# A change to a kernel

A Trainium2 kernel in raw Bass. Each change is traced through the code before it is run; then its result is given, and at the end why.

## The inputs

From the reference program:

~~~python
D_MODEL = 1024
BATCH = 1
SEQ = 256
DEPTH = 1
MEM_LEN = 256
N_MIXERS = 4
GROUP_WIDTH = D_MODEL // N_MIXERS
N_HEADS = 4
HEAD_DIM = GROUP_WIDTH // N_HEADS
GLA_KEY_DIM = HEAD_DIM // 2
GLA_LOWRANK = 16
GLA_GATE_NORM = 16.0
GDN_CONV = 4
CHUNK = 64
ROPE_BASE = 10000.0
XATTN_HEADS = 4
XATTN_HEAD_DIM = D_MODEL // XATTN_HEADS
D_FF = 2816
FFN_CONV = 3
EPS = 1e-6
IN_SPLITS = (
    GROUP_WIDTH, GROUP_WIDTH, GROUP_WIDTH, GROUP_WIDTH,
    GROUP_WIDTH, GROUP_WIDTH, GROUP_WIDTH, N_HEADS, N_HEADS, GROUP_WIDTH,
    N_HEADS * GLA_KEY_DIM, N_HEADS * GLA_KEY_DIM, GROUP_WIDTH, GLA_LOWRANK, GROUP_WIDTH,
    GROUP_WIDTH, GROUP_WIDTH, GROUP_WIDTH, GROUP_WIDTH,
)
IN_WIDTH = sum(IN_SPLITS)
DEPTH_2 = 2
GRID_W = 64
CTX_LEN = 256
D_FF_2 = 2752
N_MOD = 9
D_FOURIER = D_MODEL // 2
FOURIER_CH = 128
FOURIER_GROUPS = D_FOURIER // FOURIER_CH
D_SGU = D_MODEL // 2
SGU_CH = 128
SGU_GROUPS = D_SGU // SGU_CH
CHUNK_2 = 128
HEAD_DIM_2 = 128
N_KV_HEADS = 2
def setup_inputs(seed=0):
    out = dict(first_inputs(seed))
    for name, value in second_inputs(seed + 1).items():
        if name != "x":
            out[name + "_2"] = value
    return out
def setup_inputs(seed=0):
    import zlib
    import numpy as np
    out = dict(_drawn_inputs(seed))
    spreads = {}
    factors = {'gdn_norm_w': 8.0,
     'gla_gk_bias': 8.0,
     'gla_norm_w': 8.0,
     'hgrn_norm_w': 8.0,
     'xattn_norm_w': 8.0,
     'mem_norm_w': 8.0,
     'ffn_norm_w': 3.953,
     'final_norm_w': 2.733,
     'ctx_2': 3.536,
     'g_ffn1_2': 5.278,
     'g_mix_2': 4.672,
     'g_ffn2_2': 5.176,
     'g_v_2': 8.0,
     'b_s_2': 8.0,
     'g_q_2': 8.0,
     'g_k_2': 8.0}
    for name, (base, spread) in spreads.items():
        noise = np.random.default_rng([zlib.crc32(name.encode()), seed]).standard_normal(out[name].shape)
        drawn = base * np.exp(spread * noise) if base else spread * noise
        out[name] = __import__('jax').numpy.asarray(drawn.astype(out[name].dtype))
    for name, factor in factors.items():
        out[name] = (out[name] * factor).astype(out[name].dtype)
    return out
~~~

## The kernel

This version passes the check below. Parts that the changes do not touch are left out, as marked.

~~~python
from contextlib import ExitStack
import numpy as np
import concourse.bass as bass
from concourse import mybir
F32 = mybir.dt.float32
F32R = mybir.dt.float32r
I32 = mybir.dt.int32
ACT = mybir.ActivationFunctionType
ALU = mybir.AluOpType
AX_X = mybir.AxisListType.X
P = 128
T = 256
D = 1024
KT = D // P
SLOTS = 3
CHUNK = 2048
EPS = 1e-6
HEADS = 4
HD = 64
FF_TILES = 22
HALF = FF_TILES // 2
# ... lines 22 to 24 left out
TWO_PI_A = 6.28125
TWO_PI_B = 0.0019353071693331003
RQ, RK, BQ, BK, BV, CQ, DQ, CK, DF, RV, CV, DI, RG, BG, CG, DG = 0, 2, 4, 6, 8, 10, 11, 13, 14, 16, 18, 20, 22, 24, 26, 28
# ... lines 28 to 37 stand in the diff
        return self.size
    def src_at(self, c):
        if self.packed_last is not None and c == self.n - 1:
            return self.packed_last
        return self.dram[c]
class Step:
    def __init__(self, job, c):
        self.job, self.c = job, c
        self.g = job.base + c
        self.slot = self.g % SLOTS
        self.bank = 2 * self.slot
def steps(job):
    return [Step(job, c) for c in range(job.n)]
def build(nc, io, plan):
# ... lines 52 to 64 stand in the diff
        loads += [("mod", m) for m in range(mods_before, mods_before + count)]
        mods_before += count
    assert mods_before == MOD_CHUNKS
    place = {load: at for at, load in enumerate(loads)}
    with ExitStack() as ctx:
        def sb(name, shape, dt=F32, scope=ctx):
            return scope.enter_context(nc.sbuf_tensor(name, shape, dt))
        def sem(name):
            return ctx.enter_context(nc.semaphore(name))
        psum = ctx.enter_context(nc.psum_tensor("psum", [P, 8, 512], F32))
# ... lines 75 to 77 left out
        xc = sb("xc", [P, KT, 2 * T])
        xn_hi = sb("xn_hi", [P, KT, 2 * T], F32R)
        xn_lo = sb("xn_lo", [P, KT, 2 * T], F32R)
        small = sb("small", [P, io["small"].shape[1]])
# ... lines 82 to 85 left out
        work = sb("work", [P, 8192])
        nrm = work[:, 0:KT * 2 * T].rearrange("p (k t) -> p k t", k=KT)
        rstd = sb("rstd", [P, 2 * T])
        mean = sb("mean", [P, 2 * T])
        mods = sb("mods", [P, 144, 2])
        gains = sb("gains", [P, 6, KT])
        scales = sb("scales", [P, 6, KT, 2])
# ... lines 93 to 96 left out
        X = slice(0, T)
        C = slice(T, 2 * T)
        XC = slice(0, 2 * T)
        cols = io["cols"]
        def col(name, k=0):
            return small[:, cols[name] + k:cols[name] + k + 1]
# ... lines 103 to 108 left out
        evacuated = sem("evacuated")
# ... lines 110 to 116 left out
        def load(sp, at):
# ... lines 118 to 124 left out
            size = sizes[n] if kind == "main" else CHUNK
            src = sources[n] if kind == "main" else io["mod"][n]
            sp.dma_start(raw[:, at % SLOTS, 0:size], src).then_inc(raw_landed[at % SLOTS], 16)
        def split_hi(act, g):
            if g >= total:
                return
            slot, size = g % SLOTS, sizes[g]
# ... lines 132 to 135 left out
        def split_lo(dve, g):
            if g >= total:
                return
            slot, size = g % SLOTS, sizes[g]
# ... lines 140 to 145 left out
        def bank_free(pe, s):
            if s.g >= SLOTS:
                pe.wait_ge(evacuated, s.g + 1 - SLOTS)
        def three_passes(pe, out, lhs, rhs, first, last, group=False):
# ... lines 150 to 153 left out
        def pe_feature_major(pe, job, act_hi, act_lo, span, n_tiles=2, k_tiles=KT, before_k=None, after_chunk=None):
            for s in steps(job):
                bank_free(pe, s)
                pe.wait_ge(lo_ready, s.g + 1)
                for k in range(k_tiles):
                    if before_k is not None:
                        before_k(s, k)
                    for n in range(1 if packed(s) else n_tiles):
                        w = slice((n * k_tiles + k) * P, (n * k_tiles + k + 1) * P)
                        mm = three_passes(pe, psum[:, s.bank + n, 0:span.stop - span.start],
# ... lines 164 to 169 stand in the diff
            for s in steps(job):
                bank_free(pe, s)
                pe.wait_ge(lo_ready, s.g + 1)
                for tt in range((span.stop - span.start) // P):
# ... lines 174 to 183 left out
        n_sq, n_added, n_sum, n_mean, n_guess, n_rstd, n_scaled, n_hi, n_lo = [sem(x) for x in (
            "norm_squares", "norm_squares_added", "norm_sums", "norm_mean", "norm_guess", "norm_rstd", "norm_scaled", "norm_hi", "norm_lo")]
        class Norm:
            made, scaled, split, squared, added = 0, 0, 0, 0, 0
            def __init__(self, span, scale, shift=None, out=None, tiles=1, direct=None, pool_low=False):
# ... lines 189 to 202 left out
            def act_squares(self, act):
                for k in range(0, KT, self.tiles):
                    act.activation(nrm[:, k:k + self.tiles, 0:self.w], xc[:, k:k + self.tiles, self.span], ACT.Square).then_inc(n_sq, 1)
            def act_squares_after(self, act):
                def evac(s):
                    k = s.c * self.tiles
                    tile = slice(k, k + self.tiles)
                    act.wait_ge(evacuated, s.g + 1)
                    act.activation(nrm[:, tile, 0:self.w], xc[:, tile, self.span], ACT.Square).then_inc(n_sq, 1)
                return evac
            def pool(self, pool):
                for k in range(1, KT - self.direct):
                    pool.wait_ge(n_sq, self.squared_base + k // self.tiles + 1)
                    if k > 1 or self.added_base:
                        pool.wait_ge(n_added, self.added_base + k - 1)
                    pool.tensor_tensor(nrm[:, 0, 0:self.w], nrm[:, 0, 0:self.w], nrm[:, k, 0:self.w], ALU.add).then_inc(n_added, 1)
            def pe(self, pe):
                pe.wait_ge(n_added, self.added_base + KT - self.direct - 1)
                pe.matmul(psum[:, 6, 0:self.w], ones[:, :], nrm[:, 0, 0:self.w], start=True, stop=False)
                for k in range(KT - self.direct, KT):
                    pe.wait_ge(n_sq, self.squared_base + k // self.tiles + 1)
                    mm = pe.matmul(psum[:, 6, 0:self.w], ones[:, :], nrm[:, k, 0:self.w], start=False, stop=(k == KT - 1))
                mm.then_inc(n_sum, 1)
            def act_rest(self, act):
                self.act_guess(act)
                if self.out is None:
                    self.act_high(act, range(KT))
            def act_guess(self, act):
                act.activation(col("tables", self.j), col("freq"), ACT.Abs_reciprocal_sqrt)
                act.wait_ge(n_mean, self.j + 1)
                act.activation(rstd[:, 0:self.w], mean[:, 0:self.w], ACT.Abs_reciprocal_sqrt).then_inc(n_guess, 1)
            def act_high(self, act, tiles):
                for k in tiles:
                    act.wait_ge(n_scaled, self.scaled_base + (k + 1) * self.halves)
                    for h in range(self.halves):
                        t, o = slice(h * T, (h + 1) * T), slice(self.span.start + h * T, self.span.start + (h + 1) * T)
# ... lines 239 to 245 stand in the diff
            def dve_stats(self, dve):
                m, r, j3 = mean[:, 0:self.w], rstd[:, 0:self.w], 3 * self.j
                tmp = work[:, 7168:7168 + self.w]
                dve.wait_ge(n_sum, self.j + 1)
                dve.tensor_scalar(m, psum[:, 6, 0:self.w], 1.0 / D, EPS, ALU.mult, ALU.add).then_inc(n_mean, 1)
                dve.wait_ge(n_guess, self.j + 1)
                dve.scalar_tensor_tensor(tmp, r, -0.5, r, ALU.mult, ALU.mult).then_inc(n_rstd, 1)
                dve.wait_ge(n_rstd, j3 + 1)
                dve.tensor_tensor(tmp, tmp, m, ALU.mult).then_inc(n_rstd, 1)
                dve.wait_ge(n_rstd, j3 + 2)
# ... lines 256 to 285 stand in the diff
                def before_k(s, k):
                    if s.c == 0:
# ... lines 288 to 304 left out
        stage_sem = {name: sem(name) for name in AT}
        tensor = nc.tensor
        class order:
            def __init__(self, eng, name):
                self.eng, self.name, self.n = eng, name, 0
# ... lines 310 to 424 left out
        gcol, bcol, gam = (small[:, cols[x]:cols[x] + 8].rearrange("p (n h) -> p n h", n=2) for x in ("gcol", "bcol", "gam"))
        tailc = small[:, cols["tailc"]:cols["tailc"] + 4]
# ... lines 427 to 436 left out
        def newton(dve, o, y, v, tmp, result=None):
# ... lines 438 to 873 left out
        ctx_in = sem("ctx_in")
        post_hi, post_lo = sem("mixed_hi"), sem("mixed_lo")
        OSQ = [area(at, 2, T) for at in (768, 1792, 3072, 4608)]
        OSUM = [area(at, 2, T) for at in (1280, 0, 3584, 5120)]
        OTMP = [area(at, 2, T) for at in (2304, 2304, 4096, 5632)]
# ... lines 879 to 928 left out
        class Attention:
            units, heads_before = 0, 0
            def __init__(self, heads, parts, keys, q, k, v, scales=None, ready=None):
                self.heads, self.parts, self.keys, self.q, self.k, self.v = heads, parts, keys, q, k, v
                self.scale, self.scales, self.ready = (parts * P) ** -0.5, scales, ready
                self.u0, self.h0 = Attention.units, Attention.heads_before
                Attention.units += 2 * heads
                Attention.heads_before += heads
# ... lines 937 to 971 left out
            def act(self, act):
# ... lines 973 to 983 left out
                for u in range(2 * self.heads):
# ... lines 985 to 987 left out
                    scale = self.scale if self.scales is None else self.scales[:, u:u + 1]
                    act.activation(PROB[u % 2][:, 0:self.keys], psum[:, SCORES[u % 3], 0:self.keys], ACT.Exp, scale=scale,
                                   bias=at_col[:, u % 2:u % 2 + 1], accum_out=at_col[:, 2 + u % 2:3 + u % 2]).then_inc(at_exp, 1)
# ... lines 991 to 996 left out
            def dve(self, dve):
# ... lines 998 to 1003 left out
                def row_max(u):
                    dve.wait_ge(at_scores, self.u0 + u + 1)
                    top, bias = at_col[:, 4 + u % 2:5 + u % 2], at_col[:, u % 2:u % 2 + 1]
# ... lines 1007 to 1026 left out
        def win_pe(pe, job, c, before_k=None, midway=None):
# ... lines 1028 to 1030 left out
            n_tiles = 1 if job == "w_in_small" else 2
# ... lines 1032 to 1049 left out
        def run_act(act, job, evac, splits=True, counts=False):
            for s in steps(job):
                if splits:
                    split_hi(act, s.g + 2)
                if counts:
                    act.wait_ge(evacuated, job.base)
                if evac is not None:
                    evac(s)
        def run_dve(dve, job, evac, splits=True):
            for s in steps(job):
                last = s.c == job.n - 1
                if splits and not last:
                    split_lo(dve, s.g + 2)
                if evac is not None:
                    dve.wait_ge(evacuated, job.base)
                    evac(s)
                if splits and last:
                    split_lo(dve, s.g + 2)
        def pairs_of(s, dst, w=2):
            return dst[:, s.c * w:s.c * w + w, :]
        def act_copy_to(act, dst, func=ACT.Copy, w=T):
            def evac(s):
                act.wait_ge(chunk_done, s.g + 1)
                act.activation(pairs_of(s, dst), psum[:, s.bank:s.bank + 2, 0:w], func).then_inc(evacuated, 1)
            return evac
        def act_tokens_to(act, dst, func=ACT.Copy):
            tiles = dst.shape[1]
            def evac(s):
                act.wait_ge(chunk_done, s.g + 1)
                at = s.c * 256
                out = dst[:, :, at:at + 256]
                got = psum[:, s.bank:s.bank + 2, :].rearrange("p b (n f) -> p (b n) f", f=256)[:, 0:tiles, :]
                act.activation(out, got, func).then_inc(evacuated, 1)
            return evac
        def dve_add_gated(dve, tiles, gate, halves):
            def evac(s):
                dve.wait_ge(chunk_done, s.g + 1)
                for n in range(tiles):
                    k = s.c * tiles + n
                    tile = slice(k, k + 1)
                    for h in range(halves):
                        t = slice(h * T, (h + 1) * T)
                        x, got = xc[:, tile, t], psum[:, s.bank + n:s.bank + n + 1, t]
                        if gate is None:
                            mm = dve.tensor_tensor(x, x, got, ALU.add)
                        else:
                            mm = dve.scalar_tensor_tensor(x, got, gate[:, tile, h], x, ALU.mult, ALU.add)
                mm.then_inc(evacuated, 1)
            return evac
        ff_gate, ff_hi, ff_lo, ff_conv, ff_tap = (sem(x) for x in (
# ... lines 1100 to 1102 left out
        h_hi = sb("h_hi", [P, HALF, 2 * T], F32R, scope=later)
        h_lo = sb("h_lo", [P, HALF, 2 * T], F32R, scope=later)
# ... lines 1105 to 1107 left out
        class Feed:
            chunks = 0
            def __init__(self, name, norm, w, gate, conv=None):
# ... lines 1111 to 1117 stand in the diff
                    base = self.bases[half]
                    up, down = jobs[f"{self.name}_up{half}"], jobs[f"{self.name}_down{half}"]
                    norm_k = self.norm.ready_at_first(pe)
                    pe_feature_major(pe, up, xn_hi, xn_lo, slice(0, self.w), before_k=norm_k if half == 0 else None)
                    if half and late is not None:
                        late()
# ... lines 1124 to 1131 stand in the diff
                        b = fbuf[s.slot]
                        n = s.c + base
                        r = slice(0, HD if packed(s) else P)
# ... lines 1135 to 1139 left out
                        else:
                            k = s.c + half * HALF
                            for i in range(2):
                                tap = col("ff_conv2", k + i * FF_TILES)
                                act.activation(b[:, i, 0:T], psum[:, s.bank + i, 0:T], ACT.Copy, scale=tap).then_inc(ff_tap, 1)
                            split_hi(act, s.g + 2)
                            act.wait_ge(ff_conv, n * 4 + 2)
                            act.activation(b[:, 0, 0:T], b[:, 0, 0:T], ACT.Silu).then_inc(ff_gate, 1)
# ... lines 1148 to 1156 stand in the diff
                    base, job = self.bases[half], jobs[f"{self.name}_up{half}"]
                    def evac(s):
                        b = fbuf[s.slot]
                        n = s.c + base
                        if self.conv is not None:
                            k = s.c + half * HALF
                            for i in range(2):
                                dve.wait_ge(ff_tap, n * 2 + (i + 1))
                                for back in (1, 2):
# ... lines 1166 to 1169 left out
                                    dve.scalar_tensor_tensor(b[:, i, back:T], psum[:, s.bank + i, 0:T - back], tap, b[:, i, back:T],
                                                             ALU.mult, ALU.add).then_inc(ff_conv, 1)
# ... lines 1172 to 1180 left out
                        dve.tensor_tensor(b[r, 1, 0:self.w], b[r, 0, 0:self.w], up[up_r], ALU.mult).then_inc(evacuated, 1)
                        if self.conv is not None:
                            split_lo(dve, s.g + 2)
# ... lines 1184 to 1194 stand in the diff
                        r = slice(0, HD if packed(s) else P)
                        lo = h_lo[r, s.c:s.c + 1, 0:self.w]
                        hi = h_hi[r, s.c:s.c + 1, 0:self.w]
                        pool.tensor_tensor(lo, b[r, 1:2, 0:self.w], hi.bitcast(F32), ALU.subtract).then_inc(ff_lo, 1)
# ... lines 1199 to 1203 left out
        def mods_pe(pe, n):
# ... lines 1205 to 1221 left out
        def mod_turn(pe):
            groups_turned[0] += 1
            pe.wait_ge(mod_rows, groups_turned[0])
            for n in range(2):
                mm = pe.matmul(psum[:, 7, 256 + 32 * n:288 + 32 * n], mrow[:, n * P:(n + 1) * P], row_sums[:, :], start=True, stop=True)
            mm.then_inc(mod_turned, 1)
        def mod_rows_out(dve):
            groups_rows[0] += 1
            dve.wait_ge(mod_used, 4 * MOD_GROUP * groups_rows[0])
            if groups_rows[0] > 1:
                dve.wait_ge(mod_turned, groups_rows[0] - 1)
            dve.tensor_copy(mrow[:, :], psum[:, 7, 0:256]).then_inc(mod_rows, 1)
        def mod_columns(dve):
# ... lines 1235 to 1244 left out
            dve.scalar_tensor_tensor(scales[:, ln, :, :], mods[:, at + 8:at + 16, :], 1.0,
                                     gains[:, ln, :].unsqueeze(2).to_broadcast([P, KT, 2]), ALU.add, ALU.mult).then_inc(mod_scaled, 1)
            if ln % 3 != 1:
                dve.tensor_scalar(mods[:, at + 16:at + 24, :], mods[:, at + 16:at + 24, :], 0.5, None, ALU.mult).then_inc(mod_scaled, 1)
                dve.wait_ge(mod_scaled, 2 * ln + 2 - (ln + 1) // 3)
            else:
                dve.wait_ge(mod_scaled, 2 * ln + 1 - ln // 3)
# ... lines 1252 to 1257 stand in the diff
        later.close()
        l0 = ExitStack()
# ... lines 1260 to 1270 left out
        vsq = work[:, 5120:7168].rearrange("p (n f) -> p n f", f=P)
        vst = work[:, 7168:7184]
        vst2, vst3 = work[:, 7184:7200], work[:, 7200:7216]
# ... lines 1274 to 1281 stand in the diff
            pe.wait_ge(l0_tables_in, 16 * len(L0_TABLES))
            def channels(j):
# ... lines 1284 to 1301 left out
            pe.wait_ge(g_dve, 8)
            for tt in range(4):
# ... lines 1304 to 1310 stand in the diff
                    pe.wait_ge(o_lo, max(1, k // 2))
            pe_feature_major(pe, jobs["ab_out"], xn_hi, xn_lo, XC, before_k=branches_k)
        def branch_act(act, norm, then):
            norm.act_rest(act)
            for name in L0_TABLES:
                act.dma_start(L0_TABLES[name][:], io[name]).then_inc(l0_tables_in, 16)
# ... lines 1317 to 1327 left out
            act.activation(xn_hi[:, 0:4, :], o_t[:, 0:4, :], ACT.Copy).then_inc(o_hi, 1)
            for i in range(2):
                act.wait_ge(g_dve, 10 + 2 * i)
# ... lines 1331 to 1339 stand in the diff
                nonlocal n
                n += 1
# ... lines 1342 to 1344 left out
            dve.wait_ge(evacuated, jobs["ab_v"].base + 2)
# ... lines 1346 to 1360 left out
            def low(i, k):
                dve.wait_ge(o_hi, i + 1)
                dve.tensor_tensor(xn_lo[:, k, :], o_t[:, k, :], xn_hi[:, k, :].bitcast(F32), ALU.subtract).then_inc(o_lo, 1)
# ... lines 1364 to 1378 left out
        v2 = sb("v2", [P, 4, T], scope=l1)
        ax_cos, ax_sin = sb("ax_cos", [P, T], scope=l1), sb("ax_sin", [P, T], scope=l1)
        ax_in, r_sq, r_sum, r_mean, r_guess, r_dve, r_unit, r_turned, r_done = (sem(x) for x in (
            "axial_in", "keys_squares", "keys_sums", "keys_mean_squares", "keys_guess", "keys_dve", "keys_unit", "qk_turned", "qk_rotated"))
        s_sq, s_sum, s_mean, s_guess, s_dve = (sem(x) for x in (
# ... lines 1384 to 1389 left out
        k_all = qk12[:, 8:12, :].rearrange("p (h w) t -> p h (w t)", w=2)
        first = Norm(X, lambda k, h: col("mix_norm_w", k), direct=5)
# ... lines 1392 to 1399 stand in the diff
        feed0 = Feed("ffn", ffn, T, None, conv=True)
        feed1 = Feed("a1", n20, 2 * T, gate_of(0))
        feed2 = Feed("a2", n22, 2 * T, gate_of(2))
        feed3 = Feed("b1", n23, 2 * T, gate_of(3))
        feed4 = Feed("b2", n25, T, gate_of(5))
        k1, v1, q1 = z[:, 0:8, :], z[:, 8:16, :].rearrange("p (n a) t -> p n (a t)", n=2), z[:, 16:24, :]
        att1 = Attention(4, 2, T, lambda h, i: q1[:, 2 * h + i, :], lambda h, i: k1[:, 2 * h + i, :], lambda h, j: v1[:, j, h * T:(h + 1) * T])
        att2 = Attention(8, 1, 2 * T, lambda h, i: qk12[:, h, :], lambda h, i: k_all[:, h // 4, :], lambda h, j: v2[:, j, (h // 4) * P:(h // 4 + 1) * P],
                         q_scale, lambda pe, h: pe.wait_ge(r_done, 2 + h // 2))
        START = dict(small=small, ident=ident, ones=ones, rot=rot, row_sums=row_sums, gains=gains, b_mod=b_mod, c_in=c_in)
        residual_in, mem_in, out_in, set_up = sem("residual_in"), sem("mem_in"), sem("out_stored"), sem("constants_set")
        block = ctx.enter_context(nc.Block())
        @block.sync
        def _(sp):
            sp.dma_start(xc[:, :, X], io["x"]).then_inc(residual_in, 16)
            for name in START:
                sp.dma_start(START[name][:], io[name]).then_inc(start_in, 16)
            for at in range(len(loads)):
                load(sp, at)
                if at == SLOTS - 1:
                    sp.dma_start(xc[:, :, C], io["mem"]).then_inc(mem_in, 16)
# ... lines 1421 to 1426 left out
        def _(pe):
# ... lines 1428 to 1511 left out
            pe_feature_major(pe, jobs["w_out"], xn_hi, xn_lo, X, before_k=mixed_k)
            mod_turn(pe)
# ... lines 1514 to 1547 stand in the diff
                pe.matmul(bank(6), rot[:, :], kx, start=True, stop=True).then_inc(r_turned, 1)
            def turn_queries(n):
                pe.wait_ge(evacuated, jobs["q2"].base + n + 1)
# ... lines 1551 to 1574 left out
                        mm = pe.matmul(psum[:, 7, u:u + 1], qk_tmp[:, u // 2, u % 2 * P:u % 2 * P + P], ones[:, 0:1], start=True, stop=True)
                    mm.then_inc(s_sum, 1)
            pe_feature_major(pe, jobs["q2"], xn_hi, xn_lo, X, after_chunk=beside_queries)
# ... lines 1578 to 1584 stand in the diff
            n25.pe(pe)
            feed4.pe(pe)
            last.pe(pe)
        @block.scalar
        def _(act):
# ... lines 1590 to 1596 left out
            act.wait_ge(n_lo, first.split_base + KT)
# ... lines 1598 to 1663 left out
            act.dma_start(xc[:, :, C], io["ctx"]).then_inc(ctx_in, 16)
# ... lines 1665 to 1673 left out
            cross.act_rest(act)
            run_act(act, jobs["wv"], act_tokens_to(act, v1), counts=True)
            run_act(act, jobs["wq"], act_copy_to(act, q1), counts=True)
# ... lines 1677 to 1695 stand in the diff
            def keys(s):
                act.wait_ge(chunk_done, s.g + 1)
                act.activation(k_all, psum[:, s.bank:s.bank + 2, :], ACT.Copy).then_inc(evacuated, 1)
            run_act(act, jobs["k2"], keys, counts=True)
            act.wait_ge(evacuated, jobs["k2"].base + 1)
            act.activation(keys_tmp, keys4, ACT.Square).then_inc(r_sq, 1)
            def queries(s):
# ... lines 1703 to 1707 left out
                act.activation(pairs_of(s, qk_tmp), got, ACT.Square).then_inc(s_sq, 1)
                act.activation(pairs_of(s, qk12), got, ACT.Copy, scale=col("g_q")).then_inc(evacuated, 1)
            run_act(act, jobs["q2"], queries, counts=True)
            def values(s):
                act.wait_ge(s_mean, 1)
                act.activation(q_scale, q_mean, ACT.Abs_reciprocal_sqrt).then_inc(s_guess, 1)
                act_tokens_to(act, v2)(s)
            run_act(act, jobs["v2"], values, counts=True)
# ... lines 1716 to 1722 stand in the diff
            dve.memset(zeros[:, :], 0.0).then_inc(set_up, 1)
            dve.memset(c_pad[:, :, :], 0.0).then_inc(set_up, 1)
# ... lines 1725 to 1821 left out
            run_dve(dve, jobs["wv"], None)
            run_dve(dve, jobs["wq"], None)
# ... lines 1824 to 1839 stand in the diff
            run_dve(dve, jobs["k2"], None)
            n = 0
            def o(ins):
# ... lines 1843 to 1846 left out
            def turned(x, b, at):
# ... lines 1848 to 1851 left out
                dve.tensor_tensor(x, x, turn_tmp, ALU.add).then_inc(r_done, 1)
                dve.wait_ge(r_done, at)
            def queries(s):
                if s.c == 0:
                    dve.wait_ge(r_sum, 1)
                    dve.tensor_scalar(k_mean, psum[:, 6:8, :].rearrange("p b (n t) -> p (b n) t", t=T), 1.0 / P, EPS, ALU.mult, ALU.add).then_inc(r_mean, 1)
# ... lines 1858 to 1881 left out
            dve.scalar_tensor_tensor(q_scale, q_tmp, 1.5, q_scale, ALU.add, ALU.mult).then_inc(s_dve, 1)
# ... lines 1883 to 1893 left out
        def _(pool):
            first.pool(pool)
            memory.pool(pool)
            memory.pool_lows(pool)
            gated_pool_first(pool)
# ... lines 1899 to 1906 stand in the diff
            n22.pool(pool)
            feed2.pool(pool)
            n23.pool(pool)
# ... lines 1910 to 1959 left out
def tiles_fm(w, n_tiles=2):
# ... lines 1961 to 1971 left out
def down(w):
# ... lines 1973 to 1976 left out
def kernel(**inp):
# ... lines 1978 to 1981 left out
    arrays, io = {}, {}
    def give(name, a):
        a = np.ascontiguousarray(a)
        arrays[f"in_{name}"] = a
        io[name] = nc.dram_tensor(f"in_{name}", a.shape, mybir.dt.from_np(a.dtype), kind="ExternalInput").ap()
# ... lines 1987 to 2005 left out
    give("w_in_g", tiles_fm(np.concatenate([part[n] for n in "rg bg cg dg".split()], 1)))
# ... lines 2007 to 2012 left out
    give("w_out", tiles_fm(inp["w_out"][0]))
    give("wk", tiles_fm(inp["xattn_wk"][0]))
    give("wv", tiles_tm(inp["xattn_wv"][0]))
    give("wq", tiles_fm(inp["xattn_wq"][0]))
    give("wo", tiles_fm(inp["xattn_wo"][0]))
# ... lines 2018 to 2024 left out
        for half in range(2):
# ... lines 2026 to 2032 left out
    give("ab_a", tiles_fm(ab[:, 0:512]))
    give("ab_u", tiles_fm(ab[:, 512:1024]))
    give("ab_v", tiles_tm(ab[:, 1024:1536]))
    give("ab_out", tiles_fm(inp["w_out_ab_2"][0]))
# ... lines 2037 to 2039 left out
    give("v2", tiles_tm(qkv[:, 1280:1536]))
    give("wo2", tiles_fm(inp["w_o_2"][0]))
# ... lines 2042 to 2047 left out
    blocks, cols, width = [], {}, 0
# ... lines 2049 to 2053 left out
        cols[name] = width
# ... lines 2055 to 2073 left out
            for tile in range(2):
                head_gain[i * HD:(i + 1) * HD, 2 + 2 * j + tile] = inp[name][0]
# ... lines 2076 to 2082 stand in the diff
    io["out"] = nc.dram_tensor("out", (P, KT, T), F32, kind="ExternalOutput").ap()
    full, dn = CHUNK, HALF * P
    plan = [("w_in_r", 3, full), ("w_in_d", 3, full), ("w_in_small", 1, full // 2), ("w_in_b", 5, full), ("w_in_g", 4, full)]
    plan += [(name, 4, full) for name in ("w_out", "wk", "wv", "wq", "wo")]
    def feed(name):
        jobs = []
        for half in range(2):
# ... lines 2090 to 2098 left out
~~~

## The check

Each version is built for the chip and then run in the instruction-level simulator with its race detector on. The run must end, and the outputs must be finite and agree with the reference within bounds. A version can fail by a data race, a semaphore race, a deadlock, NaN or inf, wrong values, a read of memory that it has not written, or a refusal by the build. The simulator fills memory that was never written with NaN and refuses most reads of bytes that still belong to an earlier tile.

## Change 1, to the kernel above

~~~diff
--- before.py
+++ after.py
@@ -28,10 +28,29 @@
 Z_TILES = 30
 MOD_CHUNKS, MOD_GROUP = 72, 12
 C_AT = 2 * MOD_GROUP - 2
-MODS_DURING = dict(w_out=12, wv=3, wq=3, wo=3, ffn_up0=3, ffn_down1=3, a1_up0=9, ab_a=3, ab_out=4, a2_up0=5, a2_down1=3, b1_up0=5, b1_up1=4, wo2=12)
+MODS_BEHIND = {
+    "w_in_g": {3: (12, 2)},
+    "wk": {3: (1, 1)},
+    "wq": {3: (3, 1)},
+    "wo": {3: (3, 1)},
+    "ffn_down1": {7: (4, 1)},
+    "a1_up0": {1: (1, 1)},
+    "a1_up1": {2: (1, 1), 4: (1, 1), 6: (1, 1), 8: (1, 1)},
+    "a1_down1": {0: (1, 1), 1: (1, 1), 3: (1, 1), 5: (1, 1), 7: (4, 1)},
+    "ab_v": {1: (3, 1)},
+    "ab_out": {3: (4, 1)},
+    "a2_up0": {c: (1, 1) for c in (1, 3, 5, 7, 9)},
+    "a2_down1": {7: (4, 1)},
+    "b1_up0": {c: (1, 1) for c in (1, 3, 5, 7, 9)},
+    "b1_down0": {1: (1, 1), 3: (1, 1), 5: (1, 1)},
+    "b1_down1": {7: (4, 1)},
+    "v2": {0: (8, 2)},
+}
+def mods_behind(name, c):
+    return MODS_BEHIND.get(name, {}).get(c, (0, 1))[0]
 class Job:
-    def __init__(self, base, n, size, dram, packed_last=None):
-        self.base, self.n, self.size, self.dram, self.packed_last = base, n, size, dram, packed_last
+    def __init__(self, name, base, n, size, dram, packed_last=None):
+        self.name, self.base, self.n, self.size, self.dram, self.packed_last = name, base, n, size, dram, packed_last
     def size_at(self, c):
         if self.packed_last is not None and c == self.n - 1:
             return self.size // 2
@@ -52,13 +71,13 @@
     jobs = {}
     sizes, sources = [], []
     for name, n, size, dram in plan:
-        job = jobs[name] = Job(len(sizes), n, size, dram, io.get(f"{name}_last"))
+        job = jobs[name] = Job(name, len(sizes), n, size, dram, io.get(f"{name}_last"))
         sizes += [job.size_at(c) for c in range(n)]
         sources += [job.src_at(c) for c in range(n)]
     total = len(sizes)
     loads = []
     mods_before = 0
-    mods_after = {jobs[name].base + 1: count for name, count in MODS_DURING.items()}
+    mods_after = {jobs[name].base + c + ahead: count for name, behind in MODS_BEHIND.items() for c, (count, ahead) in behind.items()}
     for g in range(total):
         loads.append(("main", g))
         count = mods_after.get(g, 0)
@@ -164,6 +183,8 @@
                                           (w_hi[:, s.slot, w], w_lo[:, s.slot, w]),
                                           (act_hi[:, k, span], act_lo[:, k, span]), k == 0, k == k_tiles - 1)
                 mm.then_inc(chunk_done, 1)
+                if s.c + 1 < job.n:
+                    mods_pe(pe, mods_behind(job.name, s.c))
                 if after_chunk is not None:
                     after_chunk(s.c)
         def pe_token_major(pe, job, span, after_tile=None):
@@ -239,7 +260,7 @@
                         if self.shift is None:
                             act.activation(xn_hi[:, k, o], nrm[:, k, t], ACT.Copy).then_inc(n_hi, 1)
                         else:
-                            act.activation(xn_hi[:, k, o], nrm[:, k, t], ACT.Identity, bias=self.shift(k, h)).then_inc(n_hi, 1)
+                            act.activation(xn_hi[:, k, o], self.dst(k, t), ACT.Identity, bias=self.shift(k, h)).then_inc(n_hi, 1)
             def dve(self, dve):
                 self.dve_stats(dve)
                 self.dve_scaled(dve, range(KT))
@@ -256,30 +277,33 @@
                 dve.scalar_tensor_tensor(r, tmp, 1.5, r, ALU.add, ALU.mult).then_inc(n_rstd, 1)
                 dve.wait_ge(n_rstd, j3 + 3)
             def dve_scaled(self, dve, tiles):
+                for k in tiles:
+                    self.dve_scale(dve, k)
+                    if self.out is None and k and not self.pool_low:
+                        self.dve_low(dve, k - 1)
+                if self.out is None and not self.pool_low:
+                    self.dve_low(dve, KT - 1)
+            def dve_scale(self, dve, k):
                 r = rstd[:, 0:self.w]
-                def low(k):
-                    dve.wait_ge(n_hi, self.split_base + (k + 1) * self.halves)
-                    for h in range(self.halves):
-                        t, o = slice(h * T, (h + 1) * T), slice(self.span.start + h * T, self.span.start + (h + 1) * T)
-                        if self.shift is None:
-                            dve.tensor_tensor(xn_lo[:, k, o], nrm[:, k, t], xn_hi[:, k, o].bitcast(F32), ALU.subtract).then_inc(n_lo, 1)
-                        else:
-                            dve.scalar_tensor_tensor(xn_lo[:, k, o], nrm[:, k, t], self.shift(k, h), xn_hi[:, k, o].bitcast(F32),
-                                                     ALU.add, ALU.subtract).then_inc(n_lo, 1)
-                for k in tiles:
-                    for h in range(self.halves):
-                        t, o = slice(h * T, (h + 1) * T), slice(self.span.start + h * T, self.span.start + (h + 1) * T)
-                        dst = nrm[:, k, t] if self.out is None else self.out[:, k, t]
-                        dve.scalar_tensor_tensor(dst, xc[:, k, o], self.scale(k, h), r[:, t], ALU.mult, ALU.mult).then_inc(n_scaled, 1)
-                    if self.out is None and k and not self.pool_low:
-                        low(k - 1)
-                if self.out is None and not self.pool_low:
-                    low(KT - 1)
+                for h in range(self.halves):
+                    t, o = slice(h * T, (h + 1) * T), slice(self.span.start + h * T, self.span.start + (h + 1) * T)
+                    dve.scalar_tensor_tensor(self.dst(k, t), xc[:, k, o], self.scale(k, h), r[:, t], ALU.mult, ALU.mult).then_inc(n_scaled, 1)
+            def dve_low(self, dve, k):
+                dve.wait_ge(n_hi, self.split_base + (k + 1) * self.halves)
+                for h in range(self.halves):
+                    t, o = slice(h * T, (h + 1) * T), slice(self.span.start + h * T, self.span.start + (h + 1) * T)
+                    if self.shift is None:
+                        dve.tensor_tensor(xn_lo[:, k, o], nrm[:, k, t], xn_hi[:, k, o].bitcast(F32), ALU.subtract).then_inc(n_lo, 1)
+                    else:
+                        dve.scalar_tensor_tensor(xn_lo[:, k, o], self.dst(k, t), self.shift(k, h), xn_hi[:, k, o].bitcast(F32),
+                                                 ALU.add, ALU.subtract).then_inc(n_lo, 1)
             def pool_lows(self, pool):
                 for k in range(KT):
                     pool.wait_ge(n_hi, self.split_base + k + 1)
                     pool.tensor_tensor(xn_lo[:, k, self.span], nrm[:, k, 0:self.w], xn_hi[:, k, self.span].bitcast(F32),
                                        ALU.subtract).then_inc(n_lo, 1)
+            def dst(self, k, t):
+                return nrm[:, k, t] if self.out is None else self.out[:, k, t]
             def ready(self, pe, k):
                 pe.wait_ge(n_lo, self.split_base + (k + 1) * self.halves)
             def ready_at_first(self, pe):
@@ -1111,7 +1135,10 @@
                 self.name, self.norm, self.w, self.gate, self.conv = name, norm, w, gate, conv
                 self.bases = [Feed.chunks, Feed.chunks + HALF]
                 Feed.chunks += FF_TILES
-            def pe(self, pe, halfway=None, late=None):
+            def pe(self, pe, halfway=None, late=None, before_down=None, within_down=None):
+                def after_down(c):
+                    if c == 1 and within_down is not None:
+                        within_down()
                 for half in range(2):
                     if half and halfway is not None:
                         halfway()
@@ -1124,8 +1151,11 @@
                     def hidden_k(s, k):
                         if s.c == 0 and k in (0, HALF - 1):
                             pe.wait_ge(ff_lo, base + (HALF - 1 if k == 0 else HALF))
-                    pe_feature_major(pe, down, h_hi, h_lo, slice(0, self.w), n_tiles=1, k_tiles=HALF, before_k=hidden_k)
-            def act(self, act, then):
+                    if not half and before_down is not None:
+                        before_down()
+                    pe_feature_major(pe, down, h_hi, h_lo, slice(0, self.w), n_tiles=1, k_tiles=HALF, before_k=hidden_k,
+                                     after_chunk=after_down if half else None)
+            def act(self, act, then, within_up=None, before_down=None, beside_down=None):
                 for half in range(2):
                     base, job = self.bases[half], jobs[f"{self.name}_up{half}"]
                     def evac(s):
@@ -1148,9 +1178,13 @@
                         act.wait_ge(evacuated, s.g + 1)
                         out = h_hi[r, s.c:s.c + 1, 0:self.w]
                         act.activation(out, b[r, 1:2, 0:self.w], ACT.Copy).then_inc(ff_hi, 1)
+                        if not half and s.c == 6 and within_up is not None:
+                            within_up()
                     run_act(act, job, evac, splits=self.conv is None)
-                    run_act(act, jobs[f"{self.name}_down{half}"], then.act_squares_after(act) if half else None)
-            def dve(self, dve, halfway=None, late=None):
+                    if not half and before_down is not None:
+                        before_down()
+                    run_act(act, jobs[f"{self.name}_down{half}"], then if half else beside_down)
+            def dve(self, dve, halfway=None, late=None, before_down=None, beside_down=None):
                 for half in range(2):
                     if half and halfway is not None:
                         halfway()
@@ -1184,11 +1218,20 @@
                     run_dve(dve, job, evac, splits=self.conv is None)
                     if half and late is not None:
                         late()
-                    run_dve(dve, jobs[f"{self.name}_down{half}"], dve_add_gated(dve, 1, self.gate, self.w // T))
-            def pool(self, pool):
+                    add = dve_add_gated(dve, 1, self.gate, self.w // T)
+                    def add_and(s):
+                        add(s)
+                        if not half and beside_down is not None:
+                            beside_down(s)
+                    if not half and before_down is not None:
+                        before_down()
+                    run_dve(dve, jobs[f"{self.name}_down{half}"], add_and)
+            def pool(self, pool, within_up=None):
                 for half in range(2):
                     base, job = self.bases[half], jobs[f"{self.name}_up{half}"]
                     for s in steps(job):
+                        if not half and s.c == 8 and within_up is not None:
+                            within_up()
                         n = s.c + base
                         b = fbuf[s.slot]
                         pool.wait_ge(ff_hi, n + 1)
@@ -1252,6 +1295,46 @@
         def modulated(ln, span, tiles=1, direct=None):
             at = (ln // 3) * 72 + (ln % 3) * 24
             return Norm(span, lambda k, h: scales[:, ln, k, h:h + 1], lambda k, h: mods[:, at + k, h:h + 1], tiles=tiles, direct=direct)
+        class ContextNorm(Norm):
+            def act_squares(self, act):
+                act.wait_ge(ctx_in, 16)
+                act.wait_ge(n_lo, ffn.split_base + KT)
+                for k in range(0, KT, self.tiles):
+                    act.activation(nrm[:, k:k + self.tiles, 0:T], xc[:, k:k + self.tiles, C], ACT.Square).then_inc(n_sq, 1)
+        class FinalNorm(Norm):
+            def __init__(self, scale, shift):
+                super().__init__(X, scale, shift)
+                self.w = 2 * T
+            def act_squares_after(self, act):
+                def evac(s):
+                    act.wait_ge(evacuated, s.g + 1)
+                    act.activation(nrm[:, s.c, 0:T], xc[:, s.c, X], ACT.Square, scale=col("final_norm_w", s.c)).then_inc(final_sq, 1)
+                    act.activation(nrm[:, s.c, T:2 * T], xc[:, s.c, X], ACT.Square).then_inc(n_sq, 1)
+                return evac
+            def dve_stats(self, dve):
+                m, r, j3 = mean[:, :], rstd[:, :], 3 * self.j
+                tmp = work[:, 7168:7168 + 2 * T]
+                dve.wait_ge(n_sum, self.j + 1)
+                dve.tensor_scalar(m[:, C], psum[:, 6, C], 1.0 / D, EPS, ALU.mult, ALU.add).then_inc(final_mean, 1)
+                dve.wait_ge(final_mean, 1)
+                dve.scalar_tensor_tensor(m[:, X], m[:, C], D * EPS, psum[:, 6, X], ALU.mult, ALU.add).then_inc(n_mean, 1)
+                dve.wait_ge(n_mean, self.j + 1)
+                dve.wait_ge(n_guess, self.j + 1)
+                dve.scalar_tensor_tensor(tmp, r, -0.5, r, ALU.mult, ALU.mult).then_inc(n_rstd, 1)
+                dve.wait_ge(n_rstd, j3 + 1)
+                dve.tensor_tensor(tmp, tmp, m, ALU.mult).then_inc(n_rstd, 1)
+                dve.wait_ge(n_rstd, j3 + 2)
+                dve.scalar_tensor_tensor(r, tmp, 1.5, r, ALU.add, ALU.mult).then_inc(n_rstd, 1)
+                dve.wait_ge(n_rstd, j3 + 3)
+            def dve_residual(self, dve):
+                for k in range(KT):
+                    dve.scalar_tensor_tensor(xc[:, k, X], xc[:, k, X], col("final_norm_w", k), rstd[:, C], ALU.mult, ALU.mult).then_inc(final_x, 1)
+        final_sq, final_mean, final_x, final_scale = (sem(x) for x in ("final_squares", "final_mean", "final_residual", "final_scale"))
+        joint = small[:, cols["joint"]:cols["joint"] + KT]
+        def final_gains(dve):
+            w = small[:, cols["final_norm_w"]:cols["final_norm_w"] + KT]
+            dve.scalar_tensor_tensor(joint, scales[:, 0, :, 0], D ** 0.5, w, ALU.mult, ALU.mult).then_inc(final_scale, 1)
+            dve.wait_ge(final_scale, 1)
         def gate_of(ln):
             at = (ln // 3) * 72 + (ln % 3) * 24 + 16
             return mods[:, at:at + KT, :]
@@ -1274,8 +1357,9 @@
         l0_tables_in, f_mid, f_mid_out, f_sum, f_sum_out, g_dve, g_act, g_pe, o_hi, o_lo = (sem(x) for x in (
             "l0_tables_in", "fourier_channels", "fourier_channels_out", "fourier_tokens", "fourier_tokens_out", "gating_dve",
             "gating_rsqrt", "gating_mixed", "branch_hi", "branch_lo"))
-        def branch_pe(pe, norm):
+        def branch_pe(pe, norm, turn):
             pe_feature_major(pe, jobs["ab_a"], xn_hi, xn_lo, XC, before_k=norm.ready_at_first(pe))
+            turn()
             pe_feature_major(pe, jobs["ab_u"], xn_hi, xn_lo, XC)
             pe_token_major(pe, jobs["ab_v"], XC)
             pe.wait_ge(evacuated, jobs["ab_v"].base + 2)
@@ -1304,7 +1388,7 @@
                 for g in range(4):
                     mm = pe.matmul(psum[:, GATING[g], tt * P:(tt + 1) * P], v_t[:, tt, g * P:(g + 1) * P], ws_t[:, g, :], start=True, stop=True)
             mm.then_inc(g_pe, 1)
-            mods_pe(pe, 4)
+            mods_pe(pe, mods_behind("ab_v", 1))
             pe.wait_ge(g_dve, 12)
             def branches_k(s, k):
                 if s.c == 0 and k in (0, 4, 6):
@@ -1331,9 +1415,12 @@
                 k = slice(4 + 2 * i, 6 + 2 * i)
                 act.activation(xn_hi[:, k, :], o_t[:, k, :], ACT.Copy).then_inc(o_hi, 1)
             run_act(act, jobs["ab_out"], then.act_squares_after(act))
-        def branch_dve(dve, norm):
+        def branch_dve(dve, norm, rows_out, columns):
             norm.dve(dve)
-            for name in ("ab_a", "ab_u", "ab_v"):
+            rows_out()
+            run_dve(dve, jobs["ab_a"], None)
+            columns()
+            for name in ("ab_u", "ab_v"):
                 run_dve(dve, jobs[name], None)
             n = 0
             def o(ins):
@@ -1392,8 +1479,9 @@
         memory = Norm(C, lambda k, h: col("mem_norm_w", k), tiles=2, pool_low=True)
         cross = Norm(X, lambda k, h: col("xattn_norm_w", k), tiles=2)
         ffn = Norm(X, lambda k, h: col("ffn_norm_w", k), tiles=2)
-        between = Norm(X, lambda k, h: col("final_norm_w", k), out=xc[:, :, X])
-        n20, n21 = modulated(0, XC, direct=5), modulated(1, XC)
+        n20c = ContextNorm(C, lambda k, h: scales[:, 0, k, 1:2], lambda k, h: mods[:, k, 1:2], tiles=4, direct=4)
+        n20 = FinalNorm(lambda k, h: col("joint", k), lambda k, h: mods[:, k, 0:1])
+        n21 = modulated(1, XC)
         n22, n23, n24 = modulated(2, XC, 2), modulated(3, XC), modulated(4, XC)
         n25 = modulated(5, X, 2)
         last = Norm(X, lambda k, h: col("g_final", k), out=nrm)
@@ -1514,34 +1602,33 @@
             memory.ready(pe, KT - 1)
             pe_feature_major(pe, jobs["wk"], xn_hi, xn_lo, C)
             cross.pe(pe)
-            mods_pe(pe, 3)
+            mods_pe(pe, mods_behind("wk", 3))
             pe_token_major(pe, jobs["wv"], C)
             cross.ready(pe, KT - 1)
-            mods_pe(pe, 3)
             pe_feature_major(pe, jobs["wq"], xn_hi, xn_lo, X)
             pe.wait_ge(evacuated, jobs["wq"].base + jobs["wq"].n)
             att1.pe(pe)
-            mods_pe(pe, 3)
+            mods_pe(pe, mods_behind("wq", 3))
             pe.wait_ge(at_lo, att1.heads)
             pe_feature_major(pe, jobs["wo"], xn_hi, xn_lo, X)
             ffn.pe(pe)
-            mods_pe(pe, 3)
-            feed0.pe(pe, lambda: mod_turn(pe), lambda: mods_pe(pe, 3))
-            between.pe(pe)
-            mods_pe(pe, 4)
+            mods_pe(pe, mods_behind("wo", 3))
+            feed0.pe(pe, before_down=lambda: n20c.pe(pe))
+            pe.wait_ge(final_sq, KT)
             n20.pe(pe)
-            mods_pe(pe, 5)
+            mods_pe(pe, mods_behind("ffn_down1", 7))
             feed1.pe(pe, lambda: mod_turn(pe))
             n21.pe(pe)
-            mods_pe(pe, 3)
-            branch_pe(pe, n21)
+            mods_pe(pe, mods_behind("a1_down1", 7))
+            branch_pe(pe, n21, lambda: mod_turn(pe))
             n22.pe(pe)
-            mods_pe(pe, 5)
-            feed2.pe(pe, lambda: mod_turn(pe), lambda: mods_pe(pe, 3))
+            mods_pe(pe, mods_behind("ab_out", 3))
+            feed2.pe(pe, lambda: mod_turn(pe))
             n23.pe(pe)
-            mods_pe(pe, 5)
-            feed3.pe(pe, lambda: mods_pe(pe, 4), lambda: mod_turn(pe))
+            mods_pe(pe, mods_behind("a2_down1", 7))
+            feed3.pe(pe, late=lambda: mod_turn(pe))
             n24.pe(pe)
+            mods_pe(pe, mods_behind("b1_down1", 7))
             pe_feature_major(pe, jobs["k2"], xn_hi, xn_lo, XC, before_k=n24.ready_at_first(pe))
             def turn_keys():
                 pe.wait_ge(r_unit, 1)
@@ -1578,7 +1665,7 @@
             pe_token_major(pe, jobs["v2"], XC, beside_values)
             pe.wait_ge(evacuated, jobs["v2"].base + 1)
             pe.wait_ge(s_mean, 1)
-            att2.pe(pe, lambda u: mods_pe(pe, 1) if 2 <= u < 14 else None)
+            att2.pe(pe, lambda u: mods_pe(pe, 1) if u in (2, 3, 5, 6, 8, 9, 11, 12) else None)
             mod_turn(pe)
             pe.wait_ge(at_lo, att1.heads + att2.heads)
             pe_feature_major(pe, jobs["wo2"], xn_hi, xn_lo, X)
@@ -1677,19 +1764,15 @@
             att1.act(act)
             run_act(act, jobs["wo"], ffn.act_squares_after(act))
             ffn.act_rest(act)
-            feed0.act(act, between)
-            between.act_rest(act)
-            act.wait_ge(ctx_in, 16)
-            for k in range(KT):
-                act.wait_ge(n_scaled, between.scaled_base + k + 1)
-                act.activation(nrm[:, k, :], xc[:, k, :], ACT.Square).then_inc(n_sq, 1)
+            feed0.act(act, n20.act_squares_after(act), within_up=lambda: n20c.act_squares(act), before_down=lambda: n20c.act_guess(act),
+                      beside_down=lambda s: n20c.act_high(act, range(s.c, s.c + 1)))
             n20.act_rest(act)
-            feed1.act(act, n21)
+            feed1.act(act, n21.act_squares_after(act))
             branch_act(act, n21, n22)
             n22.act_rest(act)
-            feed2.act(act, n23)
+            feed2.act(act, n23.act_squares_after(act))
             n23.act_rest(act)
-            feed3.act(act, n24)
+            feed3.act(act, n24.act_squares_after(act))
             act.dma_start(ax_cos[:, :], io["ax_cos"]).then_inc(ax_in, 16)
             act.dma_start(ax_sin[:, :], io["ax_sin"]).then_inc(ax_in, 16)
             n24.act_rest(act)
@@ -1716,7 +1799,7 @@
             att2.act(act)
             run_act(act, jobs["wo2"], n25.act_squares_after(act))
             n25.act_rest(act)
-            feed4.act(act, last)
+            feed4.act(act, last.act_squares_after(act))
             last.act_rest(act)
         @block.vector
         def _(dve):
@@ -1824,16 +1907,21 @@
             att1.dve(dve)
             run_dve(dve, jobs["wo"], dve_add_gated(dve, 2, None, 1))
             ffn.dve(dve)
-            mod_rows_out(dve)
-            feed0.dve(dve, lambda: mod_columns(dve))
-            between.dve(dve)
+            def context_stats():
+                n20c.dve_stats(dve)
+                final_gains(dve)
+            def context_tile(s):
+                n20c.dve_scale(dve, s.c)
+                if s.c:
+                    n20c.dve_low(dve, s.c - 1)
+            feed0.dve(dve, lambda: n20c.dve_low(dve, KT - 1), None, context_stats, context_tile)
             n20.dve(dve)
-            mod_rows_out(dve)
-            feed1.dve(dve, lambda: mod_columns(dve))
-            branch_dve(dve, n21)
+            n20.dve_residual(dve)
+            dve.wait_ge(final_x, KT)
+            feed1.dve(dve, lambda: mod_columns(dve), before_down=lambda: mod_rows_out(dve))
+            branch_dve(dve, n21, lambda: mod_rows_out(dve), lambda: mod_columns(dve))
             n22.dve(dve)
-            mod_rows_out(dve)
-            feed2.dve(dve, lambda: mod_columns(dve))
+            feed2.dve(dve, lambda: mod_columns(dve), before_down=lambda: mod_rows_out(dve))
             n23.dve(dve)
             feed3.dve(dve, lambda: mod_rows_out(dve), lambda: mod_columns(dve))
             n24.dve(dve)
@@ -1899,8 +1987,7 @@
             delta_pool(pool)
             cross.pool(pool)
             ffn.pool(pool)
-            feed0.pool(pool)
-            between.pool(pool)
+            feed0.pool(pool, lambda: n20c.pool(pool))
             n20.pool(pool)
             feed1.pool(pool)
             n21.pool(pool)
@@ -2076,7 +2163,7 @@
     block("head_gain", head_gain)
     block("g_q", inp["g_q_2"].T)
     block("g_k", inp["g_k_2"].T)
-    for name, n in (("gcol", 8), ("bcol", 8), ("gam", 8), ("tailc", 4), ("att", 8)):
+    for name, n in (("joint", 8), ("gcol", 8), ("bcol", 8), ("gam", 8), ("tailc", 4), ("att", 8)):
         block(name, np.zeros((P, n)))
     io["cols"] = cols
     give("small", np.concatenate(blocks, 1))
~~~

### Trace

1. Hunks in order.
- MODS_DURING becomes MODS_BEHIND, with a (count, ahead) pair per job and chunk. `Job` gains a name. `mods_after` is now keyed by `base + c + ahead`. This touches the load order, the 3 `raw` slots, `raw_landed` and `mod_used`.
- `pe_feature_major` calls `mods_pe` after every chunk except a job's last.
- Norm: the methods are split up and `dst` is added (`nrm`, `xn_lo`, `n_scaled`, `n_lo`).
- Feed: new hooks in pe, act, dve and pool.
- ContextNorm and FinalNorm are added, with `final_*` semaphores and the `joint` columns. They use PSUM bank 6, `mean`, `rstd` and `work[7168:7680]`.
- `branch_pe` and `branch_dve` take turn, rows and columns hooks.
- `between` is removed. n20 becomes n20c (context) plus a FinalNorm over X.
- The PE, ACT, DVE and Pool programs are reordered to match. att2 runs mods at 8 units.
- `small` gains 8 zeroed columns named joint.

2. Totals. The counts are w_in_g 12, wk 1, wq 3, wo 3, ffn_down1 4, a1_up0 1, a1_up1 4, a1_down1 8, ab_v 3, ab_out 4, a2_up0 5, a2_down1 4, b1_up0 5, b1_down0 3, b1_down1 4, v2 8. Running sums: 12, 13, 16, 19, 23, 24, 28, 36, 39, 43, 48, 52, 57, 60, 64, 72. `assert mods_before == MOD_CHUNKS` holds. The groups of 12 end at w_in_g, a1_up0, a1_down1, a2_up0, b1_down0 and v2. The turns stand after w_out, at feed1 halfway, after ab_a, at feed2 halfway, at feed3 late and after att2. att2 runs mods at (2, 3, 5, 6, 8, 9, 11, 12), which is 8. The counts agree.

3. Load order. `loads.append(("main", g))` comes first, then that key's mods. Each load goes to `raw[:, at % SLOTS, 0:size]` with SLOTS = 3, so load `at` overwrites load `at - 3`. The guard itself is in lines 118 to 124, which are left out. It must hold the load until its predecessor is consumed, or else an unread chunk is overwritten. A main chunk is consumed by its splits, and a mod chunk by `mods_pe`, which `mod_used` counts. The SP stream issues loads in order, so one held load holds all later ones.

4. Is a single mod inside a job safe? Take a1_up0 `{1: (1, 1)}`, key base+2. Positions: main b+2 at p, mod at p+1, b+3 at p+2, b+4 at p+3, b+5 at p+4. Load b+5 needs the mod's slot, and PE runs that mod right after chunk 1. Chunk 1 needs only b+1 split. Nothing circular here.

5. wk `{3: (1, 1)}`: key wk.base+4 is wv b+0. Positions: wv b+0 at p, mod at p+1, wv b+1 at p+2. Load b+1 takes the slot of p-1, which is main wk 3 and is split earlier. The `split_hi(s.g + 2)` at wk's last step can therefore proceed. `w_in_g {3: (12, 2)}` has key w_out.base+1, the same place as the old `w_out=12`.

6. Now wq `{3: (3, 1)}`. The plan gives wq 4 chunks followed by wo, so the key is wq.base+4 = wo b+0. Positions: wo b+0 at p, mods at p+1, p+2 and p+3, wo b+1 at p+4. Load p+4 reuses the slot of p+1, the first mod. Does anything ask for wo b+1 before PE uses that mod?

7. ACT runs `run_act(act, jobs["wq"], act_copy_to(act, q1), counts=True)`. In `run_act` each step does `split_hi(act, s.g + 2)` first and `evac(s)` afterwards.
- Step 0 splits wq 2 and evacuates chunk 0.
- Step 1 splits wq 3 and evacuates chunk 1.
- Step 2 splits wq.base+4 = wo b+0, which lies ahead of the mods, and evacuates chunk 2.
- Step 3 splits wq.base+5 = wo b+1 before evacuating chunk 3.

The split reads `raw`, so it needs wo b+1 landed. Its wait is in left-out lines 132 to 135; without one it would read bytes of another load.

8. PE at that point runs `pe_feature_major(pe, jobs["wq"], ...)`. For c = 3, `if s.c + 1 < job.n` is 4 < 4, false, so no mods run there. Next comes `pe.wait_ge(evacuated, jobs["wq"].base + jobs["wq"].n)`, then `att1.pe(pe)`, and only then `mods_pe(pe, mods_behind("wq", 3))`. The evacuated target includes chunk 3, whose increment is `act.activation(...).then_inc(evacuated, 1)` in `act_copy_to`, behind the split of wo b+1.

9. The circle: ACT waits for wo b+1 to land. SP holds that load until the first mod of p+1 is used. PE uses the mod only after `evacuated` reaches wq.base+4. That count needs ACT's step 3. Could another engine supply the increment? DVE's `run_dve(dve, jobs["wq"], None)` has no evac, so it adds none. Could an earlier `mods_pe` drain this mod? Beforehand PE has run 12 and then wk's 1, exactly the mods loaded before. The diff removes the `mods_pe(pe, 3)` that stood before the wq job. In the passing code the `wo=3` mods were loaded after wo.base+1, so both chunks that ACT splits ahead landed first. The new key is one chunk earlier, and three mods are enough to fill every slot.

10. The same shape recurs for `ffn_down1 {7: (4, 1)}`. The mods stand between a1_up0 b+0 and b+1. ACT's step 7 splits b+1 before its squares, while PE waits `pe.wait_ge(final_sq, KT)` ahead of the mods. It is met later than wq.

11. Other places, briefly. FinalNorm's `final_sq` and `n_sq` are each raised 8 times on ACT. `joint` is written by `final_gains` and waited through `final_scale`. The two columns of `m` are ordered by `final_mean`. `dve_residual` ends with `dve.wait_ge(final_x, KT)`. The n20c stages on DVE, ACT and Pool follow the feed0 hooks. The Pool additions inside n20c depend on left-out `Norm.__init__` lines, which do not alter the earlier stop.

12. Weighing. The wq circle is fixed by program order alone, holds on every schedule and comes before any of the new norms run. The slot guard and the landed wait are among the unprinted parts. The Trainium skill's page on debugging hangs lists an unsatisfiable set of semaphore waits as a usual cause of a hang, and that fits this circle. The forecast is that the run stops with ACT, SP and PE waiting on one another at the end of wq.

Verdict before the run: it deadlocks (chance of passing: 7 in 100).

### Result

The version deadlocked.

~~~text
DeadlockException: Deadlock detected!
simulate(): machine quiescent with 52 timeline(s) still parked — deadlock:
  core 0 I-14119: parked on SemWait { wait: SyncWait { sync_type: semaphore, id: 101, ant_name: Some("raw_landed1"), wait_mode: sem_ge_imm, wait_value: Some(272), wait_reg: None }, receive_overhead_ns: 4 }
  core 0 I-16512: parked on SemWait { wait: SyncWait { sync_type: semaphore, id: 105, ant_name: Some("hi_ready"), wait_mode: sem_ge_imm, wait_value: Some(34), wait_reg: None }, receive_overhead_ns: 7 }
  core 0 I-167: parked on SemWait { wait: SyncWait { sync_type: semaphore, id: 110, ant_name: Some("mod_chunk_used"), wait_mode: sem_ge_imm, wait_value: Some(56), wait_reg: None }, receive_overhead_ns: 0 }
[cut]
~~~

## Trying a fix

Steps 6 to 9 hold: chunk 33 is load 49, hence `raw_landed1` 272 and `hi_ready` 34; `mod_chunk_used` 56 is the fourteenth mod. The message is cut. Groups of three or four mods at job boundaries need two chunks ahead; `b1_down1`'s also meet key sums in bank 7.

~~~diff
--- before.py
+++ after.py
@@ -32,18 +32,17 @@
     "w_in_g": {3: (12, 2)},
     "wk": {3: (1, 1)},
-    "wq": {3: (3, 1)},
-    "wo": {3: (3, 1)},
-    "ffn_down1": {7: (4, 1)},
+    "wq": {3: (3, 2)},
+    "wo": {3: (3, 2)},
+    "ffn_down1": {7: (4, 2)},
     "a1_up0": {1: (1, 1)},
     "a1_up1": {2: (1, 1), 4: (1, 1), 6: (1, 1), 8: (1, 1)},
-    "a1_down1": {0: (1, 1), 1: (1, 1), 3: (1, 1), 5: (1, 1), 7: (4, 1)},
-    "ab_v": {1: (3, 1)},
-    "ab_out": {3: (4, 1)},
+    "a1_down1": {0: (1, 1), 1: (1, 1), 3: (1, 1), 5: (1, 1), 7: (4, 2)},
+    "ab_v": {1: (3, 2)},
+    "ab_out": {3: (4, 2)},
     "a2_up0": {c: (1, 1) for c in (1, 3, 5, 7, 9)},
-    "a2_down1": {7: (4, 1)},
+    "a2_down1": {7: (4, 2)},
     "b1_up0": {c: (1, 1) for c in (1, 3, 5, 7, 9)},
     "b1_down0": {1: (1, 1), 3: (1, 1), 5: (1, 1)},
-    "b1_down1": {7: (4, 1)},
-    "v2": {0: (8, 2)},
+    "v2": {0: (12, 2)},
 }
 def mods_behind(name, c):
@@ -1629,5 +1628,4 @@
             feed3.pe(pe, late=lambda: mod_turn(pe))
             n24.pe(pe)
-            mods_pe(pe, mods_behind("b1_down1", 7))
             pe_feature_major(pe, jobs["k2"], xn_hi, xn_lo, XC, before_k=n24.ready_at_first(pe))
             def turn_keys():
@@ -1666,5 +1664,5 @@
             pe.wait_ge(evacuated, jobs["v2"].base + 1)
             pe.wait_ge(s_mean, 1)
-            att2.pe(pe, lambda u: mods_pe(pe, 1) if u in (2, 3, 5, 6, 8, 9, 11, 12) else None)
+            att2.pe(pe, lambda u: mods_pe(pe, 1) if 2 <= u < 14 else None)
             mod_turn(pe)
             pe.wait_ge(at_lo, att1.heads + att2.heads)
~~~

Both chunks split ahead now land before each boundary group of mods. The last group runs wholly in `att2`, because `k_mean` reads key sums over all of bank 7, where four early mods would likely be lost before `mod_rows_out`. The counts still total 72 in groups of 12. Ordering inside the new context and final norms, partly on left-out lines, is untested and remains the main risk. Chance of passing: 77 in 100.

The patched version passed the check.

The run confirms that the deadlock is gone; the patched version was not run on a chip. Two chunks ahead cures the circle without added waits. Only the `"wq"` edit answers the message; the other boundaries were not tested alone. `wk` keeps its lone mod one chunk ahead, harmlessly. The bank 7 reason leans on left-out lines, a guess no run tested; that edit gives up the four mods before `k2`.

## Why change 1 failed

The rule comes from the code: load `at` reuses the slot of load `at - 3`, as `raw[:, at % SLOTS, 0:size]` shows. A chunk split before the last evacuation of a job must therefore not need the slot of a mod that PE uses only after that evacuation.

Before the change, `jobs[name].base + 1` as key let the first two chunks of a job load ahead of its mods.

A chip would hang too: the waits are the kernel's own, and the skill page on hangs lists an unsatisfiable set of semaphore waits.

The trace in hindsight. The forecast was right, by the real cause. Steps 6 to 9 decided it, and they hold. Steps 3 and 7 rested on left-out lines for the slot guard and the landed wait; the parked waits bear both out.

The second circle of step 10, at `ffn_down1`, follows from the printed code but was not run alone. Step 10 omits the nearer one at `"wo": {3: (3, 1)}`, where PE's `ffn.pe(pe)` needs squares that ACT issues behind the split of ffn_up0's second chunk. It also leaves unnamed the boundaries at `a1_down1`, `ab_out`, `a2_down1` and `b1_down1`, and likely `ab_v`. The patched version moves the mods of all these, and none was run alone. Step 11 misplaces one wait: `dve_residual` holds only its loop, and `dve.wait_ge(final_x, KT)` stands after the call in the DVE program. The stop does not turn on it.

Step 2 counts the groups but does not ask what uses bank 7 while a group is open. The four mods of `b1_down1` would open the last group before `k_mean` reads `psum[:, 6:8, :]`, and `mod_rows_out` copies `psum[:, 7, 0:256]` only later. That they would be lost is likely, not shown by a run.

To carry over. When side loads are moved within a ring of load slots, place every load by number and check that the work that frees the slot of a chunk split ahead does not itself wait for something issued behind that split; here three mods ahead of a chunk needed by the last evacuation closed a cycle.
